# A change to a kernel

A Trainium2 kernel in raw Bass. Each change is traced through the code before it is run; then its result is given, and at the end why.

## The inputs

From the reference program:

~~~python
D_MODEL = 1024
BATCH = 1
SEQ = 256
DEPTH = 4
CTX_LEN = 256
GRID_W = 64
N_MIXERS = 3
EPS = 1e-6
NA_HEADS = 16
NA_HEAD_DIM = D_MODEL // NA_HEADS
NA_KH = 8
NA_KW = 16
NA_SCALE = NA_HEAD_DIM ** -0.5
RET_HEADS = 4
RET_QK_DIM = D_MODEL // RET_HEADS
RET_V_DIM = 2 * D_MODEL // RET_HEADS
RET_CHUNK = 128
ROPE_BASE = 10000.0
CONV_WIDTH = 31
FFN_HIDDEN = 2816
FFN_CONV_WIDTH = 3
N_NA_LAYERS = (DEPTH + 2) // 3
N_RET_LAYERS = (DEPTH + 1) // 3
N_CONV_LAYERS = DEPTH // 3
kernel_name = 'hybrid_na_retnet_conformer_dit'
F32 = jnp.float32
_drawn_inputs = setup_inputs
def setup_inputs(seed: int = 0) -> dict:
    key = jax.random.key(seed)
    ks = iter(jax.random.split(key, 48))
    D = D_MODEL
    def nrm(shape, scale):
        return jax.random.normal(next(ks), shape, F32) * scale
    base_logit = jnp.log(jnp.power(2.0, 5.0 + jnp.arange(RET_HEADS, dtype=F32)) - 1.0)
    return {
        'x': nrm((BATCH, SEQ, D), 1.0),
        'c': nrm((BATCH, D), 1.0),
        'ctx': nrm((BATCH, CTX_LEN, D), 1.0),
        'c_ctx': nrm((D,), 1.0),
        'ada_w': nrm((DEPTH, D, 6 * D), D ** -0.5),
        'ada_b': nrm((DEPTH, 6 * D), 0.02),
        'norm_mix': 1.0 + nrm((DEPTH, D), 0.1),
        'norm_ffn': 1.0 + nrm((DEPTH, D), 0.1),
        'na_w_qkv': nrm((N_NA_LAYERS, D, 3 * D), D ** -0.5),
        'na_w_o': nrm((N_NA_LAYERS, D, D), D ** -0.5),
        'na_q_gain': 1.0 + nrm((N_NA_LAYERS, NA_HEAD_DIM), 0.1),
        'na_k_gain': 1.0 + nrm((N_NA_LAYERS, NA_HEAD_DIM), 0.1),
        'na_rpb': nrm((N_NA_LAYERS, NA_HEADS, 2 * NA_KH - 1, 2 * NA_KW - 1), 0.1),
        'ret_w_q': nrm((N_RET_LAYERS, D, RET_HEADS * RET_QK_DIM), D ** -0.5),
        'ret_w_k': nrm((N_RET_LAYERS, D, RET_HEADS * RET_QK_DIM), D ** -0.5),
        'ret_w_v': nrm((N_RET_LAYERS, D, RET_HEADS * RET_V_DIM), D ** -0.5),
        'ret_w_g': nrm((N_RET_LAYERS, D, RET_HEADS * RET_V_DIM), D ** -0.5),
        'ret_w_o': nrm((N_RET_LAYERS, RET_HEADS * RET_V_DIM, D), (RET_HEADS * RET_V_DIM) ** -0.5),
        'ret_gn_gain': 1.0 + nrm((N_RET_LAYERS, RET_HEADS * RET_V_DIM), 0.1),
        'ret_decay_logit': base_logit + nrm((N_RET_LAYERS, 2, RET_HEADS), 0.1),
        'cv_w_pw1': nrm((N_CONV_LAYERS, D, 2 * D), D ** -0.5),
        'cv_b_pw1': nrm((N_CONV_LAYERS, 2 * D), 0.02),
        'cv_w_dw': nrm((N_CONV_LAYERS, CONV_WIDTH, D), CONV_WIDTH ** -0.5),
        'cv_b_dw': nrm((N_CONV_LAYERS, D), 0.02),
        'cv_ln_g': 1.0 + nrm((N_CONV_LAYERS, D), 0.1),
        'cv_ln_b': nrm((N_CONV_LAYERS, D), 0.02),
        'cv_w_pw2': nrm((N_CONV_LAYERS, D, D), D ** -0.5),
        'cv_b_pw2': nrm((N_CONV_LAYERS, D), 0.02),
        'ffn_w_up': nrm((DEPTH, D, 2 * FFN_HIDDEN), D ** -0.5),
        'ffn_w_dw': nrm((DEPTH, FFN_CONV_WIDTH, FFN_HIDDEN), FFN_CONV_WIDTH ** -0.5),
        'ffn_b_dw': nrm((DEPTH, FFN_HIDDEN), 0.02),
        'ffn_w_down': nrm((DEPTH, FFN_HIDDEN, D), FFN_HIDDEN ** -0.5),
    }
def setup_inputs(seed=0):
    import zlib
    import numpy as np
    out = dict(_drawn_inputs(seed))
    spreads = {}
    factors = {'na_q_gain': 4.091,
     'na_k_gain': 4.361,
     'na_rpb': 8.0,
     'cv_b_pw1': 8.0,
     'cv_b_dw': 8.0,
     'cv_ln_b': 8.0,
     'cv_b_pw2': 6.909,
     'ffn_b_dw': 3.375}
    for name, (base, spread) in spreads.items():
        noise = np.random.default_rng([zlib.crc32(name.encode()), seed]).standard_normal(out[name].shape)
        drawn = base * np.exp(spread * noise) if base else spread * noise
        out[name] = __import__('jax').numpy.asarray(drawn.astype(out[name].dtype))
    for name, factor in factors.items():
        out[name] = (out[name] * factor).astype(out[name].dtype)
    return out
~~~

## The kernel

This version passes the check below. Parts that the changes do not touch are left out, as marked.

~~~python
from contextlib import ExitStack
import numpy as np
import concourse.bass as bass
from concourse import mybir
F32 = mybir.dt.float32
F32R = mybir.dt.float32r
ALU = mybir.AluOpType
ACT = mybir.ActivationFunctionType
AX = mybir.AxisListType.X
P = 128
D = 1024
C = D // P
CTX = 256
SEQ = 256
T = CTX + SEQ
TB = T // P
# ... lines 17 to 101 left out
def bodies(engine, count, unroll=False):
    if unroll:
        yield from range(count)
    else:
        with engine.Fori(0, count) as i:
            yield i
def peeled(engine, count):
    yield 0, True
    if count > 1:
        with engine.Fori(1, count) as i:
            yield i, False
def build(nc, x, ada, weights, ada_in, ada_bias, gain, na_gain, rpb, na_mask, rope, decay, dist, gn_gain,
# ... lines 114 to 116 left out
    with ctx:
        def sb(name, shape, dt=F32):
            return ctx.enter_context(nc.sbuf_tensor(name, shape, dt))
        def sem(name):
            return ctx.enter_context(nc.semaphore(name))
        X = sb("X", [P, C, T])
        Hhi = sb("Hhi", [P, C, T], F32R)
        with nc.sbuf_tensor("O", [P, C, TB, P], F32) as O:
# ... lines 125 to 130 left out
        hb = sb("hb", [P, 2, T])
        total = sb("total", [P, T])
        square = sb("square", [P, 2, T])
        root = sb("root", [P, T])
        last_square = root
        diagonal = root
        token_root = sb("token_root", [P, 2 * TB])
# ... lines 138 to 150 left out
        one = sb("one", [P, P])
# ... lines 152 to 159 left out
        stats = sb("stats", [P, TB, 6])
        mv = sb("mv", [P, TB, 2])
        sd4 = sb("sd4", [P, TB])
# ... lines 163 to 165 left out
        MIXER = 2 * C * T + TB * D + NA_HEADS * 6 * GRID_W + 6 * T
        RETENTION = 2 * C * T + 4 * TB * D + 2 * DIST_W
        cv = hb
# ... lines 169 to 174 left out
        _, cos_sin = region(("cos_skip", [P, 2 * C * T + 2 * TB * D], F32), ("cos_sin", [P, 2, SEQ], F32))
        QK, V, rel, prob, probT, Qz = region(
            ("QK", [P, 2 * C, T], F32), ("V", [P, TB, D], F32), ("rel", [P, NA_HEADS, 6, GRID_W], F32),
            ("prob", [P, 2, T], F32), ("probT", [P, 2, T], F32), ("Qz", [P, 2, T], F32))
        _, rel_in = region(("na_qk", [P, 2 * C * T], F32), ("rel_in", [P, NA_HEADS // 2 * 6, GRID_W], F32))
        _, na_sq, na_root = region(("na_skip", [P, 2 * C * T + TB * D + NA_HEADS * 6 * GRID_W], F32),
                                   ("na_sq", [P, 2, T], F32), ("na_root", [P, 4, T], F32))
        QKr, Vr, On, decay_t = region(
            ("QKr", [P, 2 * C, T], F32), ("Vr", [P, TB, 2 * D], F32), ("On", [P, TB, 2 * D], F32),
# ... lines 184 to 186 left out
        _, rope_t = region(("ret_skip", [P, 2 * C * T + 2 * TB * 2 * D], F32), ("rope_t", [P, 4, SEQ], F32))
        A = [[hb[:, 0, :], square[:, 0, :], square[:, 1, :]], [hb[:, 1, :], root[:, :], total[:, :]]]
        ring = [hb[:, 0, :], hb[:, 1, :], square[:, 0, :], square[:, 1, :]]
        U, Uhi, Ulo, odd, Wc, glu_s, Dhi, Dlo, w_hi, w_lo, one_d = region(
            ("U", [P, 2, 2, CTX + 2 * CONV_PAD], F32), ("Uhi", [P, 2, 2, CTX + 2 * CONV_PAD], F32R),
            ("Ulo", [P, 2, 2, CTX + 2 * CONV_PAD], F32R), ("odd", [P, 2, T], F32), ("Wc", [P, C, T], F32),
            ("glu_s", [P, 2, T], F32), ("Dhi", [P, 2, PE_TAPS, P], F32R), ("Dlo", [P, 2, PE_TAPS, P], F32R),
            ("w_hi", [P, C, PE_TAPS], F32R), ("w_lo", [P, C, PE_TAPS], F32R), ("one_d", [P, P], F32))
        bank = [ctx.enter_context(nc.psum_tensor(f"bank{b}", [P, 512], F32)) for b in range(8)]
# ... lines 196 to 230 left out
        h_hi = sem("h_hi")
# ... lines 232 to 243 left out
        exped = sem("exped")
        p_turned = sem("p_turned")
        p_copied = sem("p_copied")
        attended = sem("attended")
        inverted = sem("inverted")
        o_stored = sem("o_stored")
        o_turned = sem("o_turned")
        rope_step = sem("rope_step")
        dist_loaded = sem("dist_loaded")
        decayed = sem("decayed")
        mask_made = sem("mask_made")
        ret_scored = sem("ret_scored")
        weighted = sem("weighted")
        ret_out = sem("ret_out")
        gn_stat = sem("gn_stat")
        gn_root = sem("gn_root")
        gn_rstd = sem("gn_rstd")
        gn_done = sem("gn_done")
        gn_turned = sem("gn_turned")
        ot_copied = sem("ot_copied")
        gate_silu = sem("gate_silu")
        y_made = sem("y_made")
        y_hi = sem("y_hi")
        glu_sigmoid = sem("glu_sigmoid")
        pads_cleared = sem("pads_cleared")
        filter_split = sem("filter_split")
        diag_made = sem("diag_made")
        u_hi = sem("u_hi")
        u_lo = sem("u_lo")
        tap_done = sem("tap_done")
# ... lines 274 to 279 stand in the diff
        ln_diagonal = sem("ln_diagonal")
        ln_spread = sem("ln_spread")
        ln_centred = sem("ln_centred")
        ln_square = sem("ln_square")
        ln_scaled = sem("ln_scaled")
        ln_silu = sem("ln_silu")
        cv_y = sem("cv_y")
        ffn_tap = sem("ffn_tap")
        gelu_done = sem("gelu_done")
# ... lines 289 to 294 stand in the diff
        pe_first = mid - PE_TAPS // 2
        pe_taps = list(range(pe_first, pe_first + PE_TAPS))
        taps = [k for k in range(CONV_W) if k not in pe_taps]
        def sum_steps(r):
            return 1 + 2 * (C - 1) + 2 * (HALVED[r] == 2)
        def sum_first(r):
            return sum(sum_steps(q) for q in range(r))
        def ctx_first(r):
            return sum(HALVED[:r])
        def upto(r, tok):
            return 2 * r + 1 if tok == CT or r == 2 * DEPTH - 1 else 2 * r + 2
        def norm_tokens(layer, part):
            return XT if layer == DEPTH - 1 and part == 1 else ALL
        def residual_end(r):
            p = layers[r // 2]
            return p["up_tile"] if r % 2 else p["mix_tile"]
        def token_blocks(tok):
            return (2, 3) if tok == XT else (0, 1) if tok == CT else (0, 1, 2, 3)
        def spread_bank(r, tok):
            return bank[7 if HALVED[r] and tok == XT else 5]
        def streams(tok):
            return 2 if tok == ALL else 1
        def shared(n):
            return n < IN_V + IN_HEADS or any(p["hosts"] and p["cond_up"] <= n < p["cond_down"] for p in layers)
        def shared_before(n):
            return sum(shared(q) for q in range(n))
        def weighed(n):
            return 2 * (n + 1) - shared_before(n + 1)
        def in_down(layer, group):
            p = layers[layer]
            return [p["cond_down"] + q for q, g in enumerate(IN_DOWN[layer > 0]) if g == group] if p["hosts"] else []
        def in_out(m):
            return [IN_V + IN_HEADS + q for q, at in enumerate(IN_O) if at == m]
        def halves(tok):
            return ((1, XT),) if tok == XT else ((0, CT), (1, XT))
        FIRST_CONSTS = [(ada_bias, bias_ada), (ones, one), (identity, ident)]
# ... lines 331 to 336 left out
        def _(sp):
# ... lines 338 to 350 left out
            for layer, p in enumerate(layers):
# ... lines 352 to 359 left out
        def _(pool):
            g = nc.gpsimd
            def clear_total(r, tok):
                if r:
                    pool.wait_ge(norm_summed, upto(r - 1, XT))
                g.memset(total[:, tok], 0.0).then_inc(sum_step, 1)
            def add_square(r, nth, c, tok):
                g.tensor_tensor(square[:, c % 2, tok], X[:, c, tok], X[:, c, tok], ALU.mult).then_inc(sum_step, 1)
                pool.wait_ge(sum_step, sum_first(r) + 2 + 2 * nth)
                g.tensor_tensor(total[:, tok], total[:, tok], square[:, c % 2, tok], ALU.add).then_inc(sum_step, 1)
# ... lines 370 to 384 left out
            def pairs_staged(layer):
# ... lines 386 to 390 left out
                for half in range(2):
# ... lines 392 to 402 left out
                    g.tensor_tensor(rel[:, some * half:some * (half + 1), :, :].rearrange("p h a k -> p (h a) k"),
                                    rel_in[:, :, ::-1],
                                    mask[:, None, :].to_broadcast([P, some * 6, GRID_W]), ALU.add)\
# ... lines 406 to 428 left out
            g.memset(eps[:, :], EPS).then_inc(c_ready, 1)
            pool.wait_ge(x_loaded, 16)
            clear_total(0, ALL)
            for c in range(C - 1):
                add_square(0, c, c, ALL)
            for layer, p in enumerate(layers):
                r = 2 * layer
                if layer % 3 == 0:
                    pairs_staged(layer)
                    out_tile = p["mix_tile"] + 24
                elif layer % 3 == 1:
                    def add(dst, a0, b0):
                        return g.tensor_tensor(dst, decay_t[:, 0, a0:a0 + CTX], decay_t[:, 1, b0:b0 + CTX], ALU.add)
                    for h in range(RET_HEADS):
                        if h:
                            pool.wait_ge(mask_made, 6 * h)
                        else:
                            pool.wait_ge(rope_step, 17)
                        g.dma_start(decay_t[:, :, :], dist).then_inc(dist_loaded, 16)
                        pool.wait_ge(decayed, 2 * h + 2)
                        for b, (left, right) in enumerate((((P, 3 * P), (3 * P, P)), ((0, 2 * P), (2 * P, 0)),
                                                           ((P, 3 * P), (0, 2 * P)))):
                            if h >= 2:
                                pool.wait_ge(ret_out, 3 * (h - 2) + b + 1)
                            add(A[h % 2][b][:, CT], *left).then_inc(mask_made, 1)
                            add(A[h % 2][b][:, XT], *right).then_inc(mask_made, 1)
                    pool.wait_ge(ret_out, 3 * RET_HEADS)
                    out_tile = p["mix_tile"] + 48
                else:
                    pool.wait_ge(norm_summed, upto(r, XT))
# ... lines 459 to 464 stand in the diff
                    with pool.Fori(0, FC // 2) as i:
                        for q in range(PER_LAP):
                            scale_weights(p["cond_up"] + q, PER_LAP, i)
                if layer < DEPTH - 1:
                    after_residual(r + 2, p["down_tile"], ALL)
        @block.tensor
        def _(pe):
            t = nc.tensor
            def three(dst, st, w, hi, lo, start, stop):
                t.matmul(dst, Whi[:, st.slot, w], hi, start=start, stop=False)
                t.matmul(dst, Whi[:, st.slot, w], lo, start=False, stop=False)
                return t.matmul(dst, Wlo[:, st.slot, w], hi, start=False, stop=stop)
            def three_moving(dst, st, w, hi, lo, start, stop):
                t.matmul(dst, hi, Whi[:, st.slot, w], start=start, stop=False)
                t.matmul(dst, lo, Whi[:, st.slot, w], start=False, stop=False)
                return t.matmul(dst, hi, Wlo[:, st.slot, w], start=False, stop=stop)
            def tile(index, static, groups, hi, lo, tok, ready=None):
                pe.wait_ge(tile_free, index + 1)
                dst, k, count = bank[static % 4], 0, sum(n for _, n in groups)
                for st, n in groups:
                    pe.wait_ge(lo_split, st.n + 1)
                    for q in range(n):
                        if ready:
                            pe.wait_ge(ready[0], ready[1] + k + 1)
                        last = three(dst[:, tok], st, slice(P * q, P * q + P), hi[:, k, tok], lo[:, k, tok],
                                     k == 0, k == count - 1)
                        k += 1
                    last.then_inc(weights_used, 1)
            def two_tiles(index, steps, tok, ready):
                pe.wait_ge(tile_free, index + 2)
                pe.wait_ge(lo_split, steps[1].n + 1)
                for k in range(C):
                    pe.wait_ge(h_ready, ready + k + 1)
                    for m in range(2):
                        last = three(bank[m][:, tok], steps[m], slice(P * k, P * k + P), Hhi[:, k, tok],
# ... lines 500 to 502 left out
            def three_tiles(index, steps, ready, r):
                def third(tok):
                    for k in range(C):
                        last = three(bank[2][:, tok], steps[2], slice(P * k, P * k + P), Hhi[:, k, tok],
# ... lines 507 to 510 left out
                for k in range(C):
                    pe.wait_ge(h_ready, ready + k + 1)
                    for m in range(2):
                        three(bank[m][:, CT], steps[m], slice(P * k, P * k + P), Hhi[:, k, CT], Hlo[:, k, CT],
# ... lines 515 to 522 left out
                for k in range(C):
                    pe.wait_ge(h_ready, ready + C + k + 1)
                    for m in range(2):
                        last = three(bank[m][:, XT], steps[m], slice(P * k, P * k + P), Hhi[:, k, XT],
# ... lines 527 to 530 left out
            def last_halves(index, tiles, groups, hi, lo, r):
                for m in tiles:
                    pe.wait_ge(tile_free, index + m + 1)
                    k, count = 0, sum(n for _, n in groups[m])
                    for st, n in groups[m]:
                        pe.wait_ge(lo_split, st.n + 1)
                        for q in range(n):
                            last = three(bank[m][:, CT], st, slice(P * q, P * q + P), hi[:, k, CT], lo[:, k, CT],
                                         k == 0, k == count - 1)
                            k += 1
                    last.then_inc(ctx_made, 1)
                done = 0
                for m in tiles:
                    k = 0
                    for st, n in groups[m]:
                        for q in range(n):
                            if done == 5:
                                norm_sum(r, CT)
                            if done == 10:
                                norm_spread(r, CT)
                            last = three(bank[9 - m][:, XT], st, slice(P * q, P * q + P), hi[:, k, XT],
                                         lo[:, k, XT], k == 0, k == count - 1)
                            k, done = k + 1, done + 1
# ... lines 554 to 562 left out
            def norm_sum(r, tok):
                pe.wait_ge(sum_step, sum_first(r + 1) - (2 if tok == CT and HALVED[r] == 2 else 0))
                blocks = token_blocks(tok)
                for b in blocks:
                    t.matmul(bank[4][:, 2 * b:2 * b + 2], total[:, P * b:P * b + P], one[:, 0:2],
                             start=b == blocks[0], stop=False)
                pe.wait_ge(last_squared, upto(r, tok))
                for b in blocks:
                    last = t.matmul(bank[4][:, 2 * b:2 * b + 2], last_square[:, P * b:P * b + P], one[:, 0:2],
                                    start=False, stop=b == blocks[-1])
                last.then_inc(norm_summed, streams(tok))
            def norm_spread(r, tok):
                pe.wait_ge(norm_diagonal, upto(r, tok))
                t.matmul(spread_bank(r, tok)[:, tok], one[:, :], diagonal[:, tok], start=True, stop=True)\
                    .then_inc(norm_rstd, streams(tok))
            def tokens_major(first, count, tile0):
                for i, peeled_off in peeled(pe, count // 2):
                    for y in range(2):
                        for b in range(TB):
                            if not peeled_off:
                                pe.wait_ge(tile_free, tile0 + b + 1 + TB * (y - 1) + 2 * TB * i)
                            elif V_BANKS[y][b] < 4:
                                pe.wait_ge(tile_free, tile0 + V_BANKS[y][b] + 1)
                        for quarter in range(4):
                            st = Step(first + 4 * y + quarter, 8, i)
                            pe.wait_ge(lo_split, st.n + 1)
                            for q in range(2):
                                k = 2 * quarter + q
                                for b in range(TB):
                                    tk = slice(P * b, P * b + P)
                                    last = three_moving(bank[V_BANKS[y][b]][:, :], st, slice(512 * q, 512 * q + 512),
                                                        Hhi[:, k, tk], Hlo[:, k, tk], k == 0, k == C - 1)
                            last.then_inc(weights_used, 1)
            def na(layer, p):
# ... lines 597 to 603 left out
                for nth, tok in ((0, ALL), (1, XT if last_layer else ALL)):
                    for i, first in peeled(pe, 2):
# ... lines 606 to 609 left out
                        for m in range(4):
                            k = 8 * nth + m + 4 * i
                            if not (together and m < 3):
                                tile(p["mix_tile"] + k, m, [(steps[m], C)], Hhi, Hlo, tok)
# ... lines 614 to 646 left out
                def pair(i, first):
                    for s in range(n_units):
                        if first and s == 0:
                            pe.wait_ge(tile_free, FREE0 + p["mix_tile"] + 2 * C + TB)
                        if first and s == 2:
                            pe.wait_ge(tile_free, FREE0 + p["mix_tile"] + 2 * C + 2 * TB)
# ... lines 653 to 679 left out
                for m in range(C if last_layer else C - 2):
                    tile(p["mix_tile"] + 24 + m, m, groups[m], Hhi, Hlo, tok)
                if not last_layer:
                    last_halves(p["mix_tile"] + 28, (2, 3), groups[4:], Hhi, Hlo, 1)
            def retention(p):
                for i, first in peeled(pe, 4):
                    if first:
                        three_tiles(p["mix_tile"], [Step(p["mix"] + m) for m in range(3)], p["mix_ready"], 2)
                    for m in range(3 if first else 0, 4):
                        tile(p["mix_tile"] + m + 4 * i, m, [(Step(p["mix"] + m, 4, i), C)], Hhi, Hlo, ALL)
                tokens_major(p["v"], 4, p["mix_tile"] + 16)
                pe.wait_ge(rope_step, 17)
                def scores(h):
                    for kb in range(TB):
# ... lines 694 to 703 left out
                def mix_values(h):
                    for kb in range(TB):
                        pe.wait_ge(weighted, 3 * h + min(kb, 2) + 1)
                        for b in range(0 if kb < 2 else 2, TB):
                            if h and kb == 0:
                                pe.wait_ge(gn_done, TB * (h - 1) + b + 1)
# ... lines 710 to 718 left out
                for h in range(RET_HEADS):
                    if h + 1 < RET_HEADS:
                        scores(h + 1)
                    else:
                        pe.wait_ge(weighted, 3 * RET_HEADS)
                        for m in range(2):
                            tile(p["mix_tile"] + 32 + m, m, [(Step(p["g"] + m), C)], Hhi, Hlo, ALL)
                    mix_values(h)
                tile(p["mix_tile"] + 34, 2, [(Step(p["g"] + 2), C)], Hhi, Hlo, ALL)
                pe.wait_ge(gn_done, TB * RET_HEADS)
                for c in range(RET_VC):
                    if c >= 4:
                        pe.wait_ge(ot_copied, c - 3)
                    for b in range(TB):
                        last = t.transpose(bank[4 + c % 4][:, P * b:P * b + P], On[:, b, P * c:P * c + P], ident[:, :])
                    last.then_inc(gn_turned, 1)
                for i, first in peeled(pe, 4):
                    for m in range(3 if first else 0, 4):
                        tile(p["mix_tile"] + 32 + m + 4 * i, m, [(Step(p["g"] + m, 4, i), C)], Hhi, Hlo, ALL)
# ... lines 738 to 742 left out
            def conv(p):
                def gated(c):
                    steps = [Step(p["mix"] + 2 * c + m) for m in range(2)]
                    if c == 0:
                        three_tiles(p["mix_tile"], steps + [steps[1].ahead(1)], p["mix_ready"], 4)
                    else:
                        for m in range(1 if c == 1 else 0, 2):
                            tile(p["mix_tile"] + 2 * c + m, 2 * c + m, [(steps[m], C)], Hhi, Hlo, ALL)
                def taps_of(c):
                    k = c % 2
                    pe.wait_ge(diag_made, c + 1)
                    pe.wait_ge(u_lo, c + 1)
                    if c >= 2:
                        pe.wait_ge(taps_summed, c - 1)
                    for n, tap in enumerate(pe_taps):
                        window = slice(tap, tap + CTX)
                        hi, lo = Uhi[:, k, :, window], Ulo[:, k, :, window]
                        dst = bank[6 + k][:, :].rearrange("p (s n) -> p s n", s=2)
                        t.matmul(dst, Dhi[:, k, n, :], hi, start=n == 0, stop=False)
                        t.matmul(dst, Dhi[:, k, n, :], lo, start=False, stop=False)
                        last = t.matmul(dst, Dlo[:, k, n, :], hi, start=False, stop=n == PE_TAPS - 1)
                    last.then_inc(conv_done, 1)
                def mean_of(c):
                    pe.wait_ge(taps_summed, c + 1)
                    last = t.matmul(bank[4][:, :], one_d[:, :], Wc[:, c, :], start=c == 0, stop=c == C - 1)
                    if c == C - 1:
                        last.then_inc(ln_stat, 1)
                gated(0)
                for c in range(C):
                    if c + 1 < C:
                        gated(c + 1)
                    taps_of(c)
# ... lines 775 to 788 stand in the diff
                        two_tiles(p["mix_tile"] + 16, [Step(p["o"] + m) for m in range(2)], ALL, p["o_ready"])
                    for m in range(2 if first else 0, 4 if first else 2):
                        tile(p["mix_tile"] + 16 + m + 4 * i, m, groups[m if first else 4 + m], Hhi, Hlo, ALL)
                last_halves(p["mix_tile"] + 20, (2, 3), groups[4:], Hhi, Hlo, 5)
            def ffn(layer, p):
                last_layer = layer == DEPTH - 1
                tok = XT if last_layer else ALL
                r = 2 * layer + 1
                if last_layer:
                    norm_sum(r, tok)
                    norm_spread(r, tok)
                for i, first in peeled(pe, FC // 2):
                    steps = [Step(p["up"] + m, 4, i) for m in range(4)]
                    if first and last_layer:
                        two_tiles(p["up_tile"], steps[:2], tok, p["ffn_ready"])
                    elif first:
                        three_tiles(p["up_tile"], steps[:3], p["ffn_ready"], r)
                    for m in range(4):
                        if not (first and m < (2 if last_layer else 3)):
                            tile(p["up_tile"] + m + 4 * i, m, [(steps[m], C)], Hhi, Hlo, tok)
                groups = [[(Step(p["down"] + 3 * m + q), DOWN[q]) for q in range(3)] for m in range(C)]
                for m in range(C if last_layer else C - 1):
                    tile(p["down_tile"] + m, m, groups[m], Ghi, Glo, tok,
                         (g_ready, 2 + FC * layer) if m == 0 else None)
                if not last_layer:
                    last_halves(p["down_tile"] + 4, (3,), groups[4:], Ghi, Glo, r + 1)
            pe.wait_ge(c_ready, 3)
            for s in range(ADA_FIRST):
                if s >= 2:
                    pe.wait_ge(rows_copied, s - 1)
# ... lines 819 to 841 left out
            for layer, p in enumerate(layers):
# ... lines 843 to 850 left out
        def _(act):
# ... lines 852 to 874 left out
            def square_last(r, tok):
# ... lines 876 to 881 left out
                a.activation(last_square[:, tok], X[:, C - 1, tok], ACT.Square).then_inc(last_squared, streams(tok))
# ... lines 883 to 887 left out
            def high(r, half, first, end):
                k0 = 2 * C * r + (C * half if r < 2 * DEPTH - 1 else 0)
                hs = XT if half else CT
                for c in range(first, end):
                    act.wait_ge(norm_scaled, k0 + c + 1)
                    a.activation(Hhi[:, c, hs], ring[c % 4][:, hs], ACT.Identity,
# ... lines 894 to 916 left out
            def na(layer, p):
# ... lines 918 to 925 left out
                for nth, tok in ((0, ALL), (1, XT if last_layer else ALL)):
                    for i in bodies(act, 2):
                        for m in range(4):
# ... lines 929 to 931 left out
                            a.activation(na_sq[:, m % 2, tok], bank[m][:, tok], ACT.Square).then_inc(qk_squared, 1)
# ... lines 933 to 985 left out
                for c in range(C):
                    act.wait_ge(o_turned, C * j + c + 1)
                    a.activation(Hhi[:, c, tok], bank[c % 4][:, tok], ACT.Copy).then_inc(h_hi, 1)
# ... lines 989 to 993 left out
            def retention(p):
# ... lines 995 to 1013 left out
                for h in range(RET_HEADS):
# ... lines 1015 to 1017 left out
                    act.wait_ge(gn_stat, 2 * TB * (h + 1))
# ... lines 1019 to 1037 left out
            def conv(p):
                def diagonals(c):
                    if c >= 2:
                        act.wait_ge(conv_done, c - 1)
                    for n in range(PE_TAPS):
                        a.activation(Dhi[:, c % 2, n, :], ident[:, :], ACT.Identity,
                                     scale=w_hi[:, c, n:n + 1].bitcast(F32))
                        last = a.activation(Dlo[:, c % 2, n, :], ident[:, :], ACT.Identity,
                                            scale=w_lo[:, c, n:n + 1].bitcast(F32))
                    last.then_inc(diag_made, 1)
                a.preload_act_table(ACT.Sigmoid)
                a.activation(w_hi[:, :, :], cvf[:, :, pe_first:pe_first + PE_TAPS], ACT.Copy).then_inc(filter_split, 1)
                act.wait_ge(filter_split, 2)
                diagonals(0)
                for c in range(C):
                    k = c % 2
                    steps = [Step(p["mix"] + 2 * c + m) for m in range(2)]
                    act.wait_ge(weights_used, steps[1].n + 1)
                    a.activation(glu_s[:, k, :], bank[2 * k + 1][:, :], ACT.Sigmoid,
                                 bias=cvb[:, 1, c:c + 1]).then_inc(glu_sigmoid, 1)
                    if c == 0:
                        split(steps[0])
                    act.wait_ge(tile_free, FREE0 + p["mix_tile"] + 2 * c + 1)
                    if c == 0:
                        act.wait_ge(pads_cleared, 6)
                    if c >= 2:
                        act.wait_ge(conv_done, c - 1)
                    a.activation(Uhi[:, k, :, CONV_PAD:CONV_PAD + CTX], U[:, k, :, CONV_PAD:CONV_PAD + CTX],
                                 ACT.Copy).then_inc(u_hi, 1)
                    for m in range(1 if c == 0 else 0, 2):
                        split(steps[m])
                    if c + 1 < C:
                        diagonals(c + 1)
# ... lines 1071 to 1080 stand in the diff
                for c in range(C):
                    act.wait_ge(ln_scaled, c + 1)
                    a.activation(hb[:, c % 2, :], hb[:, c % 2, :], ACT.Silu, bias=cvb[:, 4, c:c + 1],
                                 scale=cvb[:, 3, c:c + 1]).then_inc(ln_silu, 1)
                    act.wait_ge(ln_silu, c + 1)
                    a.activation(Hhi[:, c, :], hb[:, c % 2, :], ACT.Copy).then_inc(h_hi, 1)
                a.preload_act_table(ACT.Sqrt)
                for m in range(C - 2):
                    split(Step(p["o"] + m))
            def ffn(layer, p):
                last_layer = layer == DEPTH - 1
                tok = XT if last_layer else ALL
                a.preload_act_table(ACT.Gelu_apprx_tanh)
                if layer and p["hosts"]:
                    for n in range(COND_SLOTS):
                        load_weights(p["cond_up"] + n)
                for i in bodies(act, FC // 2):
                    for m in range(4):
                        split(Step(p["up"] + m, 4, i))
                        k = m // 2
                        act.wait_ge(tile_free, FREE0 + p["up_tile"] + m + 1 + 4 * i)
                        if m % 2 == 0:
                            a.activation(cv[:, k, tok], cv[:, k, tok], ACT.Gelu_apprx_tanh).then_inc(gelu_done, 1)
                        else:
                            a.activation(Ghi[:, k + 2 * i, tok], cv[:, k, tok], ACT.Copy).then_inc(g_hi, 1)
                        if p["hosts"] and m >= 2:
                            for q in ((0,) if m == 2 else (1, 2)):
                                sum_products(p["cond_up"] + q, PER_LAP, i)
                                reload(p["cond_up"] + q, p["cond_end"], PER_LAP, i)
                if not last_layer:
# ... lines 1111 to 1134 left out
            for layer, p in enumerate(layers):
# ... lines 1136 to 1145 left out
        def _(dve):
# ... lines 1147 to 1157 left out
            def weigh(n, spare, per=0, i=0, follows=True):
# ... lines 1159 to 1165 left out
                for q, r in enumerate((1,) if shared(n) else (0, 1)):
# ... lines 1167 to 1171 left out
            def cond_store(n, per=0, i=0):
# ... lines 1173 to 1177 left out
                v.tensor_tensor(mod_slices[:, bass.ds(k - earlier + per * i, 1), :], cond_sum[:, slot:slot + 1, :],
                                bias_slices[:, bass.ds(k + per * i, 1)].unsqueeze(2).to_broadcast([P, 1, 2]), ALU.add)\
# ... lines 1180 to 1183 left out
            def ada_store(index):
                dve.wait_ge(cols_made, index + 1)
                strips = bank[7][:, :].rearrange("p (q j r) -> p q r j", j=4, r=QUAD)[:, :, 0:2, :]
                v.tensor_reduce(ada_sum[:, :, :], strips, axis=AX, op=ALU.add).then_inc(strips_added, 1)
                dve.wait_ge(strips_added, index + 1)
                v.tensor_tensor(mod_slices[:, bass.ts(index, 4), :], ada_sum[:, :, :],
                                bias_slices[:, bass.ts(index, 4)].unsqueeze(2).to_broadcast([P, 4, 2]), ALU.add)\
# ... lines 1191 to 1201 left out
            def norm_scale(r):
                layer, part = r // 2, r % 2
                dve.wait_ge(mod_ready, MODS * layer + (5 if part else 2) * C)
                v.scalar_tensor_tensor(scale[:, part, :, :],
                                       mod[:, layer % 2, C * (3 * part + 1):C * (3 * part + 2), :],
                                       1.0, gains[:, layer, part, :].unsqueeze(2).to_broadcast([P, C, 2]),
                                       ALU.add, ALU.mult).then_inc(scale_ready, 1)
                dve.wait_ge(scale_ready, r + 1)
            def normed_chunks(r, half, first, end):
                layer, part = r // 2, r % 2
                hs = XT if half else CT
                ready = layers[layer]["ffn_ready" if part else "mix_ready"]
                ready += C * half if r < 2 * DEPTH - 1 else 0
                def low(c):
                    dve.wait_ge(h_hi, ready + c + 1)
                    v.scalar_tensor_tensor(Hlo[:, c, hs], ring[c % 4][:, hs],
                                           mod[:, layer % 2, 3 * C * part + c, half:half + 1],
                                           Hhi[:, c, hs].bitcast(F32), ALU.add, ALU.subtract).then_inc(h_ready, 1)
                if first == 0:
                    dve.wait_ge(norm_rstd, upto(r, XT if half or r == 0 else CT))
                for c in range(first, end):
                    if c >= 4:
                        dve.wait_ge(h_ready, ready + c - 3)
                    v.scalar_tensor_tensor(ring[c % 4][:, hs], X[:, c, hs], scale[:, part, c, half:half + 1],
# ... lines 1226 to 1237 left out
            def norm_halves(r, tiles, add_half, following):
                for n, c in enumerate(tiles):
# ... lines 1240 to 1258 left out
            def add_half(layer, part):
                def add(m, src, half, hs, done):
                    v.scalar_tensor_tensor(X[:, m, hs], src[:, hs], mod[:, layer % 2, C * (3 * part + 2) + m, half:half + 1],
                                           X[:, m, hs], ALU.mult, ALU.add).then_inc(done, 1)
                return add
            def residual(layer, part, src, m, tok):
                for half, hs in halves(tok):
                    gate = mod[:, layer % 2, bass.ds(C * (3 * part + 2) + m, 1), half]
                    last = v.scalar_tensor_tensor(X[:, m, hs], src[:, hs], gate, X[:, m, hs], ALU.mult, ALU.add)
                last.then_inc(tile_free, 1)
            def projected(layer, part, first, stride, tok, hosted, end=0):
                r = 2 * layer + 1 + part
                dve.wait_ge(mod_ready, MODS * layer + (6 if part else 3) * C)
                whole = C - (HALVED[r] if r < 2 * DEPTH else 0)
                for m in range(whole):
                    st = Step(first + stride * m)
                    for q in range(stride - 1):
                        split(st.ahead(q))
                        for n in hosted(stride * m + q):
                            weigh(n, hb)
                    dve.wait_ge(weights_used, st.ahead(stride - 1).n + 1)
                    residual(layer, part, bank[m % 4], m, tok)
                    split(st.ahead(stride - 1))
                    for n in hosted(stride * m + stride - 1):
                        weigh(n, hb)
                if end:
                    cond_flush(end)
                if whole < C:
                    for q in range(stride * (C - whole) - 2):
                        split(Step(first + stride * whole + q))
                    norm_halves(r, tuple(range(whole, C)), add_half(layer, part),
                                [Step(first + stride * C - 2 + n) for n in range(2)])
            def tokens_major(first, count, dst, hosts=False):
                for i in bodies(dve, count // 2):
                    for y in range(2):
                        for quarter in range(4):
                            split(Step(first + 4 * y + quarter, 8, i))
                            if hosts:
                                weigh(4 * y + quarter, hb, follows=4 * y + quarter >= COND_SLOTS)
                        dve.wait_ge(weights_used, Step(first + 4 * y + 3, 8, i).n + 1)
                        for b in range(TB):
                            v.tensor_copy(dst[:, b, bass.ts(2 * i + y, 512)], bank[V_BANKS[y][b]][:, :])\
                                .then_inc(tile_free, 1)
            def na(layer, p):
# ... lines 1303 to 1305 left out
                for nth, tok in ((0, ALL), (1, XT if last_layer else ALL)):
                    part = 1 - nth
                    def normed(m, k, i, tok):
# ... lines 1309 to 1311 left out
                        v.scalar_tensor_tensor(QK[:, C * part + m + 4 * i, tok], bank[m][:, tok],
                                               qk_gain[:, j, part:part + 1],
# ... lines 1314 to 1329 left out
                def peaks(i, u):
# ... lines 1331 to 1333 left out
                    if b >= 2:
                        a0 = 2 if b == 2 else 0
                        sx = bank[u % 4][:, XT].rearrange("p (r k) -> p r k", k=GRID_W)
                        v.tensor_tensor(sx, sx, rel[:, 2 * i + par, a0:a0 + 4, :], ALU.add).then_inc(biased, 1)
# ... lines 1338 to 1347 left out
                def pair(i, first):
                    for s in range(n_units):
# ... lines 1350 to 1354 left out
                        if layer == 0 and s == 0:
                            weigh(IN_V + i, hb)
# ... lines 1357 to 1366 left out
                for c in range(C):
                    dve.wait_ge(h_hi, p["o_ready"] + c + 1)
                    v.tensor_tensor(Hlo[:, c, tok], bank[c % 4][:, tok], Hhi[:, c, tok].bitcast(F32), ALU.subtract)\
# ... lines 1370 to 1372 left out
            def retention(p):
# ... lines 1374 to 1383 left out
                for i in bodies(dve, 4):
                    for k in range(2):
# ... lines 1386 to 1400 left out
                        v.tensor_tensor(QKr[:, j + 1, XT], rope_t[:, 1, :], rope_t[:, 3, :], ALU.add)\
# ... lines 1402 to 1411 left out
                for h in range(RET_HEADS):
# ... lines 1413 to 1415 left out
                    for b in range(TB):
                        v.bn_stats(stats[:, b, :], bank[4 + b][:, :]).then_inc(gn_stat, 1)
                    dve.wait_ge(gn_stat, 2 * TB * h + TB)
                    for b in range(TB):
# ... lines 1420 to 1423 left out
                    for b in range(TB):
# ... lines 1425 to 1440 left out
            def conv(p):
                w4 = Wc[:, :, :].rearrange("p c (s n) -> p c s n", s=2)
                z4 = odd[:, :, :].rearrange("p k (s n) -> p k s n", s=2)
                inside = slice(CONV_PAD, CONV_PAD + CTX)
                def add_pe_taps(c):
                    dve.wait_ge(conv_done, c + 1)
                    dve.wait_ge(tap_done, (len(taps) + 1) * (c + 1))
                    v.scalar_tensor_tensor(Wc[:, c, :], bank[6 + c % 2][:, :], cvb[:, 2, c:c + 1], odd[:, c % 2, :],
                                           ALU.add, ALU.add).then_inc(taps_summed, 1)
                v.tensor_scalar(one_d[:, :], one[:, :], 1.0 / D, None, ALU.mult)
# ... lines 1451 to 1454 left out
                for c in range(C):
# ... lines 1456 to 1458 left out
                    pair = glu_s[:, k, :].rearrange("p (s n) -> p s n", s=2)
                    v.scalar_tensor_tensor(U[:, k, :, inside], bank[2 * k][:, :].rearrange("p (s n) -> p s n", s=2),
                                           cvb[:, 0, c:c + 1], pair, ALU.add, ALU.mult).then_inc(tile_free, 1)
                    if c == 0:
                        split(steps[0])
                    dve.wait_ge(tile_free, FREE0 + p["mix_tile"] + 2 * c + 1)
                    dve.sem_inc(tile_free, 1)
                    done = (len(taps) + 1) * c
                    for n, tap in enumerate(taps):
                        w = cvf[:, c, tap:tap + 1]
                        acc = w4[:, c, :, :] if n % 2 == 0 else z4[:, k, :, :]
                        if n < 2:
                            v.tensor_scalar(acc, U[:, k, :, tap:tap + CTX], w, None, ALU.mult).then_inc(tap_done, 1)
                        else:
                            shift = tap - mid
                            lo, hi = max(0, -shift), min(CTX, CTX - shift)
                            dve.wait_ge(tap_done, done + n - 1)
                            v.scalar_tensor_tensor(acc[:, :, lo:hi], U[:, k, :, lo + tap:hi + tap], w, acc[:, :, lo:hi],
                                                   ALU.mult, ALU.add).then_inc(tap_done, 1)
                        if n == 1:
                            dve.wait_ge(u_hi, c + 1)
                            v.tensor_tensor(Ulo[:, k, :, inside], U[:, k, :, inside],
                                            Uhi[:, k, :, inside].bitcast(F32), ALU.subtract).then_inc(u_lo, 1)
                        if n == 3 and c or n == 8:
                            split(steps[0 if n == 3 else 1])
                        if n == 14 and c:
                            add_pe_taps(c - 1)
                    dve.wait_ge(tap_done, done + len(taps))
                    v.tensor_tensor(odd[:, k, :], odd[:, k, :], Wc[:, c, :], ALU.add).then_inc(tap_done, 1)
                add_pe_taps(C - 1)
# ... lines 1489 to 1494 stand in the diff
                v.tensor_tensor(diagonal[:, :].rearrange("p (b n) -> p b n", n=P),
                                ident[:, None, :].to_broadcast([P, TB, P]),
                                token_root[:, ::2].unsqueeze(2).to_broadcast([P, TB, P]), ALU.mult)\
                    .then_inc(ln_diagonal, 1)
                dve.wait_ge(ln_spread, 1)
                def low(c):
                    dve.wait_ge(h_hi, p["o_ready"] + c + 1)
                    v.tensor_tensor(Hlo[:, c, :], hb[:, c % 2, :], Hhi[:, c, :].bitcast(F32), ALU.subtract)\
                        .then_inc(h_ready, 1)
                for c in range(C):
                    if c >= 2:
                        dve.wait_ge(h_ready, p["o_ready"] + c - 1)
                    v.tensor_tensor(hb[:, c % 2, :], Wc[:, c, :], bank[4][:, :], ALU.mult).then_inc(ln_scaled, 1)
                    if c:
                        low(c - 1)
                low(C - 1)
                def biased_out(c, src, tok):
                    dve.wait_ge(tile_free, FREE0 + p["mix_tile"] + 16 + c - 1)
                    v.tensor_scalar(glu_s[:, c % 2, tok], src[:, tok], cvb[:, 5, c:c + 1], None, ALU.add)\
                        .then_inc(cv_y, 1)
                for c in range(C - 2):
                    st = Step(p["o"] + c)
                    dve.wait_ge(weights_used, st.n + 1)
                    biased_out(c, bank[c % 4], ALL)
                    dve.wait_ge(cv_y, c + 1)
                    residual(2, 0, glu_s[:, c % 2, :], c, ALL)
                    split(st)
                def add(c, src, half, hs, done):
                    if half == 0:
                        dve.wait_ge(tile_free, FREE0 + p["mix_tile"] + 16 + c - 1)
                    v.tensor_scalar(glu_s[:, c % 2, hs], src[:, hs], cvb[:, 5, c:c + 1], None, ALU.add)\
                        .then_inc(cv_y, 1)
                    dve.wait_ge(cv_y, c + 2 * half + 1)
                    add_half(2, 0)(c, glu_s[:, c % 2, :], half, hs, done)
                norm_halves(5, (C - 2, C - 1), add, [Step(p["o"] + C - 2 + n) for n in range(2)])
            def ffn(layer, p):
# ... lines 1531 to 1533 left out
                for i, first in peeled(dve, FC // 2):
                    for m in range(4):
# ... lines 1536 to 1538 left out
                        if m % 2 == 0:
# ... lines 1540 to 1543 left out
                            v.tensor_scalar(c3, u3, f[:, 0, 1:2], f[:, 0, 3:4], ALU.mult, ALU.add).then_inc(ffn_tap, 1)
                            dve.wait_ge(ffn_tap, 2 * FC * layer + 2 * k + 1 + 4 * i)
                            v.scalar_tensor_tensor(c3[:, :, 1:], u3[:, :, :-1], f[:, 0, 0:1], c3[:, :, 1:],
                                                   ALU.mult, ALU.add).then_inc(ffn_tap, 1)
                            dve.wait_ge(ffn_tap, 2 * FC * layer + 2 * k + 2 + 4 * i)
                            v.scalar_tensor_tensor(c3[:, :, :-1], u3[:, :, 1:], f[:, 0, 2:3], c3[:, :, :-1],
                                                   ALU.mult, ALU.add).then_inc(tile_free, 1)
# ... lines 1551 to 1559 left out
                        if p["hosts"] and m < PER_LAP:
                            weigh(p["cond_up"] + m, square, PER_LAP, i, not first)
# ... lines 1562 to 1578 left out
            for layer, p in enumerate(layers):
# ... lines 1580 to 1676 left out
~~~

## The check

Each version is built for the chip and then run in the instruction-level simulator with its race detector on. The run must end, and the outputs must be finite and agree with the reference within bounds. A version can fail by a data race, a semaphore race, a deadlock, NaN or inf, wrong values, a read of memory that it has not written, or a refusal by the build. The simulator fills memory that was never written with NaN and refuses most reads of bytes that still belong to an earlier tile.

## Change 1, to the kernel above

~~~diff
--- before.py
+++ after.py
@@ -274,6 +274,8 @@
         taps_summed = sem("taps_summed")
         conv_done = sem("conv_done")
         ln_used = sem("ln_used")
+        ln_added = sem("ln_added")
+        ln_added_too = sem("ln_added_too")
         ln_stat = sem("ln_stat")
         ln_root = sem("ln_root")
         ln_rstd = sem("ln_rstd")
@@ -289,6 +291,8 @@
         g_hi = sem("g_hi")
         g_ready = sem("g_ready")
         out_stored = sem("out_stored")
+        LN_SQUARES = [total[:, :], square[:, 0, :], square[:, 1, :], hb[:, 0, :],
+                      root[:, :], hb[:, 1, :], square[:, 0, :], square[:, 1, :]]
         FREE0 = 4
         SCORED0 = 8
         mid = CONV_W // 2
@@ -459,6 +463,12 @@
                     for t in (U, Uhi, Ulo):
                         g.memset(t[:, :, :, 0:CONV_PAD].bitcast(F32), 0.0).then_inc(pads_cleared, 1)
                         g.memset(t[:, :, :, CTX + CONV_PAD:].bitcast(F32), 0.0).then_inc(pads_cleared, 1)
+                    for c in range(1, 4):
+                        pool.wait_ge(ln_square, c + 1)
+                        if c > 1:
+                            pool.wait_ge(ln_added, c - 1)
+                        g.tensor_tensor(total[:, :], total[:, :], LN_SQUARES[c], ALU.add).then_inc(ln_added, 1)
+                    pool.wait_ge(ln_used, 1)
                     out_tile = p["mix_tile"] + 16
                 after_residual(r + 1, out_tile, norm_tokens(layer, 1))
                 if p["hosts"]:
@@ -775,14 +785,20 @@
                     if c:
                         mean_of(c - 1)
                 mean_of(C - 1)
-                for c in range(C):
-                    pe.wait_ge(ln_square, c + 1)
+                def keep_warm(count):
+                    for n in range(count):
+                        t.matmul(bank[7][:, :], Hhi[:, 0, 0:P], Hhi[:, 0, :], start=True, stop=True)
+                keep_warm(30)
+                for n, (done, part) in enumerate(((ln_added, total), (ln_added_too, root))):
+                    pe.wait_ge(done, 3)
                     for b in range(TB):
-                        last = t.matmul(bank[5][:, 2 * b:2 * b + 2], square[:, c % 2, P * b:P * b + P], one[:, 0:2],
-                                        start=c == 0 and b == 0, stop=c == C - 1 and b == TB - 1)
-                    last.then_inc(ln_used, 1)
+                        last = t.matmul(bank[5][:, 2 * b:2 * b + 2], part[:, P * b:P * b + P], one[:, 0:2],
+                                        start=n == 0 and b == 0, stop=n == 1 and b == TB - 1)
+                last.then_inc(ln_used, 1)
+                keep_warm(6)
                 pe.wait_ge(ln_diagonal, 1)
                 t.matmul(bank[4][:, :], one[:, :], diagonal[:, :], start=True, stop=True).then_inc(ln_spread, 1)
+                keep_warm(14)
                 groups = [[(Step(p["o"] + m), C)] for m in range(C)]
                 for i, first in ((0, True), (1, False)):
                     if first:
@@ -1071,10 +1087,10 @@
                 a.preload_act_table(ACT.Sqrt)
                 for c in range(C):
                     act.wait_ge(ln_centred, c + 1)
-                    if c >= 2:
-                        act.wait_ge(ln_used, c - 1)
-                    a.activation(square[:, c % 2, :], Wc[:, c, :], ACT.Square).then_inc(ln_square, 1)
-                act.wait_ge(ln_used, C)
+                    if c >= 6:
+                        act.wait_ge(ln_added, c - 5)
+                    a.activation(LN_SQUARES[c], Wc[:, c, :], ACT.Square).then_inc(ln_square, 1)
+                act.wait_ge(ln_used, 1)
                 a.activation(token_root[:, :], bank[5][:, 0:2 * TB], ACT.Sqrt, bias=eps[:, :], scale=1.0 / D)\
                     .then_inc(ln_root, 1)
                 a.preload_act_table(ACT.Silu)
@@ -1489,6 +1505,11 @@
                 dve.wait_ge(ln_stat, 1)
                 for c in range(C):
                     v.tensor_tensor(Wc[:, c, :], Wc[:, c, :], bank[4][:, :], ALU.subtract).then_inc(ln_centred, 1)
+                for c in range(5, C):
+                    dve.wait_ge(ln_square, c + 1)
+                    if c > 5:
+                        dve.wait_ge(ln_added_too, c - 5)
+                    v.tensor_tensor(root[:, :], root[:, :], LN_SQUARES[c], ALU.add).then_inc(ln_added_too, 1)
                 dve.wait_ge(ln_root, 1)
                 v.reciprocal(token_root[:, :], token_root[:, :]).then_inc(ln_rstd, 1)
                 dve.wait_ge(ln_rstd, 1)
~~~

### Trace

1. Hunks in order.
 - New semaphores `ln_added` and `ln_added_too`.
 - `LN_SQUARES`: c=0 total, 1 square0, 2 square1, 3 hb0, 4 root, 5 hb1, 6 square0, 7 square1.
 - Pool in conv adds squares 1..3 into `total`, then waits on `ln_used`.
 - PE gets `keep_warm`, which writes `bank[7]` and reads `Hhi[:, 0, :]`. It sums `total` and `root` into `bank[5]`, and `ln_used` now reaches 1 rather than 8. Warm blocks of 30, 6 and 14 matmuls are added.
 - ACT writes squares into the listed slots, waits on `ln_added` for c>=6, then waits `ln_used` 1.
 - DVE adds squares 5..7 into `root`.

2. Pool chain. c=1 waits `ln_square` 2, which covers total and square0, and raises `ln_added` to 1. c=2 waits `ln_square` 3 and `ln_added` 1. c=3 waits `ln_square` 4 and `ln_added` 2, reads hb0, and ends at 3. Each read-modify-write of `total` waits for the previous one's completion, so the GpSimd core question closes. All operands are SBUF fp32, legal on this engine.

3. Slot reuse on ACT. c=6 rewrites square0 after `ln_added` >= 1, when Pool's c=1 read is complete. c=7 rewrites square1 after `ln_added` >= 2, when Pool's c=2 read is complete. c=0..5 use six different buffers. Closed by `act.wait_ge(ln_added, c - 5)`.

4. DVE chain. c=5 waits `ln_square` 6, so root (c=4) and hb1 (c=5) are written. c=6 waits 7 and `ln_added_too` 1. c=7 waits 8 and `ln_added_too` 2, ending at 3. Could this cycle with ACT? ACT needs only `ln_centred` and `ln_added`. All eight centred writes precede the additions on DVE, and Pool needs only squares 0..3. There is no cycle.

5. Do old users of the slots conflict with the new writes? `total` and `root` (the diagonal) were last read by PE in the norm of r=4. ACT's first new write follows `ln_centred` 1, after `ln_stat`, which PE signals later in program order; matmuls complete in order, by the Trainium skill's TensorE page. The ring buffers hb and square were used by DVE's `low` for r=4, earlier on DVE than `ln_centred`. The printed lines show no conv user of hb or square in between. Some conv lines are left out and are not used here.

6. Who overwrites the slots afterwards? PE waits `ln_added` 3 and `ln_added_too` 3 before the last sum, whose completion raises `ln_used` to 1. Pool waits for it before `after_residual`, where `total` and `square` are next used. DVE writes `diagonal` (root) only after `ln_root`, which ACT raises after `ln_used`. DVE's hb writes follow `ln_spread`, behind both addition chains. These close.

7. `bank[5]` group. Only n=0, b=0 has start=True, clearing the bank's bits. The other first writes at columns 2, 4 and 6 overwrite, and n=1 adds. That yields eight squares per token: 0..3 in `total`, 4..7 in `root`. The sum is right, and ACT reads the bank after `ln_used` 1.

8. `bank[7]`. `taps_of(7)` writes it, and DVE reads it in `add_pe_taps(7)`, raising `taps_summed` to 8. `mean_of(7)` waits `taps_summed` 8 before `keep_warm(30)`, so no DVE read overlaps. The next printed use is `last_halves` with m=2, `bank[9 - m]`, also a PE write, with start at k=0. The dummy product is cleared. Between, the tiles use banks 0..3. Closed.

9. Warm operands. `Hhi[:, 0, 0:P]` and `Hhi[:, 0, :]` are F32R, the dtype `three` already streams. Channel 0 was filled by `high` and waited on through `h_ready` in `gated(0)`. The read is of written bytes. A read also needs protection from the next writer, so that writer is found next.

10. Next writer of `Hhi[:, 0, :]`: ACT's `a.activation(Hhi[:, c, :], hb[:, c % 2, :], ACT.Copy)` at c=0. Its waits are `ln_scaled` 1 and `ln_silu` 1. `ln_scaled` 1 comes from DVE's product after `dve.wait_ge(ln_spread, 1)`. `ln_spread` is incremented by the matmul of `one` with `diagonal`.
 - `keep_warm(30)` and `keep_warm(6)` stand before that matmul on PE. Matmuls complete in program order, so their Hhi reads end before `ln_spread` rises. Safe.
 - `keep_warm(14)` stands after it. No instruction of that block increments anything.

11. Does another wait cover the last 14? For c=0, ACT's chain from PE runs through `ln_stat`, `ln_used` and `ln_spread`, all raised earlier in the queue. DVE's waits before the c=0 product are `ln_root`, `ln_rstd`, `ln_diagonal` (wherever it is awaited, it is raised by DVE itself) and `ln_spread`; none comes after the 14. The `tile_free` and `weights_used` counts of the output projection are met only after Hhi has been rewritten, so they cannot guard it. The `split(Step(p["o"] + m))` calls on ACT come after the copies. Nothing orders the 14 reads before the write.

12. Timing check. A 512-column matmul takes about 216 ns warm on the Trainium skill's figures for a bf16-rate stream, so 14 last about 3 µs or more. After `ln_spread`, DVE's fp32 product of 512 columns is about 0.7 µs, and ACT's Silu plus Copy begin the Hhi write roughly 1 to 2 µs in. The Silu table was preloaded before. The write thus falls inside the reading window, not merely possibly beside it.

13. Would values suffer? The warm products go into `bank[7]` and are discarded by a later start, so outputs stay finite and right. The real projection waits for `h_ready` from `o_ready`. The fault is thus purely an unordered PE read against an ACT write of the same SBUF bytes.

14. Weighing. The addition chains, slot reuse, bank 5 group and bank 7 reuse all close. The one fault is `keep_warm(14)` reading `Hhi[:, 0, :]` after the `ln_spread` increment while ACT's c=0 copy overwrites it. It occurs on every schedule as a missing order, and probably as a real overlap. The forecast is that the race detector reports a data race on Hhi.

Verdict before the run: it fails with a data race (chance of passing: 5 in 100).

### Result

The version failed with a data race.

~~~text
RaceCondition: Single-core race (core 0)
WRITE(Hhi) without proper synchronization with prior op READ(Hhi) which is PE instruction #7552, but this WRITE is only synchronized with PE instructions through #7538.
Prior Instruction I-7173 :  PE Matmult out=[dt.float32@bank7_set:[[512, 128], [1, 512]]] in=[dt.float32r@Hhi_set:[[4096, 128], [1, 512]], dt.float32r@Hhi_set:[[4096, 128], [1, 128]]] start_tensor_calc=True stop_tensor_calc=True tile_size=(128, 128) tile_position=(0, 0) 
Current Instruction I-12297 : ACT Activation wait:S[ln_silu]>=1 out=[dt.float32r@Hhi_set:[[4096, 128], [1, 512]]] in=[dt.float32@hb_set:[[1024, 128], [1, 512]], 0, 1, 0] func=ActivationFunctionType.Copy  update:S[h_hi]++1
~~~

## Trying a fix

Steps 10 and 11 found it. PE #7538 is the `ln_spread` matmul and #7552 the last of `keep_warm(14)`; ACT's first `Hhi` copy, I-12297, is ordered only through #7538. It needs the fourteenth read's completion, here a second `ln_spread` count awaited by that copy.

~~~diff
--- before.py
+++ after.py
@@ -788,5 +788,6 @@
                 def keep_warm(count):
                     for n in range(count):
-                        t.matmul(bank[7][:, :], Hhi[:, 0, 0:P], Hhi[:, 0, :], start=True, stop=True)
+                        last = t.matmul(bank[7][:, :], Hhi[:, 0, 0:P], Hhi[:, 0, :], start=True, stop=True)
+                    return last
                 keep_warm(30)
                 for n, (done, part) in enumerate(((ln_added, total), (ln_added_too, root))):
@@ -799,5 +800,5 @@
                 pe.wait_ge(ln_diagonal, 1)
                 t.matmul(bank[4][:, :], one[:, :], diagonal[:, :], start=True, stop=True).then_inc(ln_spread, 1)
-                keep_warm(14)
+                keep_warm(14).then_inc(ln_spread, 1)
                 groups = [[(Step(p["o"] + m), C)] for m in range(C)]
                 for i, first in ((0, True), (1, False)):
@@ -1100,4 +1101,6 @@
                                  scale=cvb[:, 3, c:c + 1]).then_inc(ln_silu, 1)
                     act.wait_ge(ln_silu, c + 1)
+                    if c == 0:
+                        act.wait_ge(ln_spread, 2)
                     a.activation(Hhi[:, c, :], hb[:, c % 2, :], ACT.Copy).then_inc(h_hi, 1)
                 a.preload_act_table(ACT.Sqrt)
~~~

The copy of channel 0 now waits for all fourteen reads, and PE completes matmuls in order. DVE still waits for `ln_spread` 1; the second increment follows the counted one on PE, so it is no semaphore race. The warm block waits, through `ln_diagonal` and `ln_root`, only for ACT work that stands before that copy, so no deadlock arises. Other channels are not read by it. The remaining risk is a second fault in left-out lines, or a left-out use of `ln_spread`, which seems unlikely. Chance of passing: 90 in 100.

The patched version passed the check.

The run confirms that the order after the fourteenth read removes the reported race and shows no second fault in this check; the patched version was not run on a chip. It cures the fault and keeps all three filler blocks. It gives up the overlap of ACT's channel 0 copy, and of ACT's later work, with the last block. Placing that block before the `ln_spread` matmul would also order it, but would hold DVE back too.

## Why change 1 failed

The rule, from the message, is that an engine's write needs synchronization with every prior read by another engine of the bytes it overwrites; an increment on a matmul covers the PE instructions up to that matmul, not those queued behind. Before the change, no printed PE read of `Hhi` stood between the gated tiles and the output projection, so `ln_spread` came after all of the earlier reads.

On a chip the two accesses could overlap too, but the dummy product goes to `bank[7]` and is not used. `last_halves` writes there with start at k=0, and by the Trainium skill's PSUM page that overwrites, so by the printed code outputs stay right (not run).

The trace in hindsight. Steps 10 and 11 decided it, and their conclusion holds. Step 11's list of DVE waits is inexact: DVE also waits for `ln_stat`, `ln_square` and `ln_added_too`, and in the printed lines it is PE, not DVE, that waits for `ln_diagonal`; none of these waits covers the fourteen reads.

Step 8 is false in one clause: "The dummy product is cleared." A start clears the `has_written` bits, not the data; `last_halves` overwrites only the `XT` columns of `bank[7]`.

Step 12 rested on a guess: 216 ns is the bf16 figure, used for F32R operands, so "not merely possibly" is an estimate. 14 x 216 ns is 3.02 µs. The message settles the missing order, not the overlap on a chip. Step 5 left open the conv lines that are left out; the run of the patched version reports no fault there.

To carry over. When compute reads such as filler matmuls are added to an engine's queue, find the next writer of the bytes they read and check that its waits lead back, directly or through other engines, to an increment on a compute instruction or a drain of that engine that comes at or after the last added read, since a read placed behind the last increment that the writer's waits reach is not covered by them.
